# A change to a kernel

A Trainium2 kernel in Tile. Each change is traced through the code before it is run; then its result is given, and at the end why.

## The inputs

From the reference program:

~~~python
D_MODEL = 1024
BATCH = 1
SEQ = 1024
DEPTH = 1
MLA_HEADS = 8
QK_NOPE = 64
QK_ROPE = 32
V_DIM = 64
Q_LORA = 384
KV_LORA = 256
ROPE_BASE = 10000.0
Q_BLOCK = 128
MLA_OUT = MLA_HEADS * V_DIM
RWKV_HEADS = 8
RWKV_HEAD = 64
RWKV_DIM = RWKV_HEADS * RWKV_HEAD
DECAY_LORA = 64
AAA_LORA = 64
GATE_LORA = 128
LNX_EPS = 64e-5
N_DIR = 2
N_BRANCH = 2
MLA_IN = Q_LORA + KV_LORA + QK_ROPE
RWKV_IN = 3 * RWKV_DIM + N_DIR * DECAY_LORA + N_DIR * AAA_LORA + GATE_LORA
GATE_IN = N_BRANCH * D_MODEL
IN_DIM = MLA_IN + RWKV_IN + GATE_IN
N_GROUPS = 4
EXPERTS_PER_GROUP = 8
N_EXPERTS = N_GROUPS * EXPERTS_PER_GROUP
TOP_K = 2
D_EXPERT = 256
MOE_BLOCK = 128
NORM_EPS = 1e-6
DEPTH_2 = 2
N_MIXERS = 2
HEAD_DIM = 64
N_Q_HEADS = D_MODEL // HEAD_DIM
N_KV_HEADS = N_Q_HEADS // 4
GQA_GROUP = N_Q_HEADS // N_KV_HEADS
WINDOW = 128
BLOCK = 128
ROT_DIM = HEAD_DIM // 4
ROPE_THETA = 500000.0
LRU_WIDTH = D_MODEL
LRU_BLOCKS = 4
LRU_BLOCK_W = LRU_WIDTH // LRU_BLOCKS
CONV_WIDTH = 4
def setup_inputs(seed=0):
    out = dict(first_inputs(seed))
    for name, value in second_inputs(seed + 1).items():
        if name != "x":
            out[name + "_2"] = value
    return out
def setup_inputs(seed=0):
    import zlib
    import numpy as np
    out = dict(_drawn_inputs(seed))
    spreads = {}
    factors = {'q_norm_g': 8.0,
     'kv_norm_g': 8.0,
     'k_k': 62.824,
     'lnx_g': 29.592,
     'lnx_b': 29.685,
     'gate_b': 8.0,
     'router_group_b': 23.763,
     'router_expert_b': 27.484,
     'attn_sink_2': 64.0,
     'lru_b_rgate_2': 56.771,
     'lru_b_igate_2': 33.373,
     'w_up': 3.797,
     'a0': 4.512,
     'k_a': 6.872,
     'r_k': 3.189,
     'norm_ffn_g': 6.366}
    for name, (base, spread) in spreads.items():
        noise = np.random.default_rng([zlib.crc32(name.encode()), seed]).standard_normal(out[name].shape)
        drawn = base * np.exp(spread * noise) if base else spread * noise
        out[name] = __import__('jax').numpy.asarray(drawn.astype(out[name].dtype))
    for name, factor in factors.items():
        out[name] = (out[name] * factor).astype(out[name].dtype)
    return out
~~~

## The kernel

This version passes the check below. Parts that the changes do not touch are left out, as marked.

~~~python
from contextlib import ExitStack
import numpy as np
import concourse.bass as bass
import concourse.tile as tile
from concourse import mybir
F32 = mybir.dt.float32
F32R = mybir.dt.float32r
BF16 = mybir.dt.bfloat16
I32 = mybir.dt.int32
AF = mybir.ActivationFunctionType
OP = mybir.AluOpType
AX = mybir.AxisListType
T = 1024
D = 1024
KD = D // 128
NPAIR = 4
CH = 64
# ... lines 18 to 72 left out
def _vectors(i):
    cols, o = [], 0
    def add(name, a):
# ... lines 76 to 79 left out
        cols.append(a)
# ... lines 81 to 92 left out
def arrays(i):
# ... lines 94 to 101 left out
    order = list(range(1536, 1920))
    for p in range(4):
        for s in range(3):
            order += [512 * s + 128 * p + c for c in range(128)]
    idx = [RW0 + c for c in order] + list(range(640))
# ... lines 107 to 121 left out
    for h in range(8):
        n, r, w = wq[:, h, :64], wq[:, h, 64:], wq[:, h, sw]
        hq.append(np.concatenate([r, w, n] if h % 2 else [n, r, w], 1))
# ... lines 125 to 164 left out
    a["w13"] = _chunks(np.concatenate([i["w1"][0], i["w3"][0]], 2))
    a["w2"] = np.ascontiguousarray(i["w2"][0].reshape(32, 2, 128, 1024).transpose(0, 2, 1, 3)).reshape(32, 128, 2048)
    return a
class Prog:
    def __init__(self, tc, A):
        self.tc, self.nc, self.A = tc, tc.nc, A
    def consts(self, pool, temp):
        nc = self.nc
        tiles = []
        for p, n in ((temp, "cstb"), (pool, "cst")):
            t = p.tile([128, self.A[n].shape[1]], F32, name=n)
            nc.sync.dma_start(t, self.A[n])
            tiles.append(t)
# ... lines 178 to 214 left out
    def v(self, name, j=None):
        o, n = VOFF[name]
        if j is None:
            return self.vec[:, o:o + n]
        return self.vec[:, o + j:o + j + 1]
    def split(self, hi, lo, src):
        return self.nc.scalar.activation(hi, src, AF.Copy), self.nc.vector.tensor_sub(lo, src, hi.bitcast(F32))
# ... lines 222 to 233 left out
    def mm3(self, ps, lh, ll, rh, rl, first, last):
        t = self.nc.tensor
        t.matmul(ps, lh, rh, start=first, stop=False)
        t.matmul(ps, lh, rl, start=False, stop=False)
        t.matmul(ps, ll, rh, start=False, stop=last)
    def order(self, later, first):
        self.tc.add_manual_dep(later.ins, first.ins.name, mybir.DependencyInfo(
            mybir.DependencyClass.NoSync, mybir.DependencyReason.DATA), reason="one accumulation at a time")
# ... lines 242 to 264 left out
def s1(P, hpool, wpool, psum, dbg=None):
    nc, A = P.nc, P.A
# ... lines 267 to 281 left out
def z_tile(P, spool, psum, hT, m, use):
    nc = P.nc
    hh, hl = hT
    raw = spool.tile([128, KD, 128], F32, name="w_raw", bufs=1)
    nc.sync.dma_start(raw, P.A["w_in"][m].rearrange("p (k c) -> p k c", c=128))
    wh = spool.tile([128, KD, 128], F32R, name="w_hi")
    wl = spool.tile([128, KD, 128], F32R, name="w_lo")
    P.split(wh, wl, raw)
# ... lines 290 to 295 left out
def phase_a(P, zpool, spool, psum, hT, after=lambda j: None):
# ... lines 297 to 310 left out
    for m in range(37):
# ... lines 312 to 323 left out
        elif m < 20:
# ... lines 325 to 337 left out
            src = pt[:, 0:16].rearrange("p (b o) -> p b o", o=2)[:, :, 0]
            if j in (0, 3):
                nc.vector.tensor_copy(P.sms[:, w], src)
            else:
                nc.vector.tensor_add(P.sms[:, w], P.sms[:, w], src)
# ... lines 343 to 367 left out
class Rwkv:
    def __init__(self, P, pool, big, tmp, pc):
        self.P, self.pool, self.big, self.tmp, self.pc = P, pool, big, tmp, pc
# ... lines 371 to 379 left out
    def own(self, dram, pool, psw):
# ... lines 381 to 387 left out
        for b in range(4):
            t = pool.tile([128, NH, 128], F32, name=f"bd{b}", bufs=1)
            self.P.nc.gpsimd.memset(t, 0.0)
            self.bd.append(t)
    def ps(self, u=None):
        if not isinstance(u, int):
            return (self.pc if u is None else u).tile([128, 2, 512], F32, name="pc")[:, 0]
# ... lines 395 to 400 left out
    def load(self, name, src, g):
        t = self.t(name)
        self.P.nc.sync.dma_start(t, src[:, HT * g:HT * g + HT])
        return t
# ... lines 405 to 407 left out
    def stats(self, src, scale, u=None):
        P, nc, ps = self.P, self.P.nc, self.ps(u)
        for b in range(4):
            nc.tensor.matmul(ps[:, 2 * b:2 * b + 2], src[:, 128 * b:128 * b + 128], P.c("h2"), start=True, stop=True)
# ... lines 412 to 415 left out
        P, nc, ps = self.P, self.P.nc, self.ps(u)
# ... lines 417 to 422 left out
    def keys(self, p, g):
        P, nc, tmp = self.P, self.P.nc, self.tmp
        k = self.load("k", P.zr[3 * p + 1], g)
# ... lines 426 to 435 left out
        P, nc, ps = self.P, self.P.nc, self.ps(0)
# ... lines 437 to 455 left out
    def gram(self, lb, AR, da, mask, dr):
        P, nc = self.P, self.P.nc
        for g in range(2):
# ... lines 459 to 464 left out
            if mask is None:
# ... lines 466 to 469 left out
    def prep(self, p, d, g):
        P, nc, pool, tmp = self.P, self.P.nc, self.pp, self.pp
# ... lines 472 to 492 left out
        W = self.t("t0")
        nc.scalar.activation(W, cum, AF.Exp, scale=-CDEC)
# ... lines 495 to 497 left out
        k = self.load("k", P.zr[3 * p + 1], tg)
        kn = self.load("nkk", P.kn[p], tg)
# ... lines 500 to 505 left out
        r = self.load("r", P.zr[3 * p], tg)
# ... lines 507 to 521 left out
        v = self.load("v", P.zr[3 * p + 2], tg)
# ... lines 523 to 537 left out
    def inverse(self, p):
        P, nc, pool = self.P, self.P.nc, self.pp
# ... lines 540 to 546 left out
        at = lambda u, h, b: slice(32 * u + 16 * h + 8 * b, 32 * u + 16 * h + 8 * b + 8)
        for u in units:
            for h, b in part:
                nc.sync.dma_start(Ld[at(u, h, b)], L[u, rows(h, b), :, 32 * b:32 * b + 32].rearrange("j c t -> c j t"))
# ... lines 551 to 562 left out
        for u in units:
# ... lines 564 to 569 left out
            for x, t in ((0, Xn), (1, XT)):
                for h, b in part:
                    nc.sync.dma_start(t[rows(h, b), :, 32 * b:32 * b + 32], E[at(u, h, b), x].rearrange("c i j -> i c j"))
# ... lines 573 to 584 left out
    def finish(self, p, g, u=None):
        P, nc, tmp = self.P, self.P.nc, self.tmp
        y, y1 = self.load("y0", P.yd[p], g), self.load("y1", P.yd[4 + p], 1 - g)
# ... lines 588 to 600 left out
        ks, k1 = self.load("kds", P.kd[2 * p], g), self.load("kd1", P.kd[2 * p + 1], 1 - g)
        nc.vector.tensor_add(ks, ks, k1[:, ::-1])
        bo = self.load("r", P.zr[3 * p], g)
        v = self.load("v", P.zr[3 * p + 2], g)
        sg = self.load("sgd", P.sgd, g)
# ... lines 606 to 616 left out
def rwkv_chain(P, pool, psum, p):
# ... lines 618 to 621 left out
    def mm(ps, terms):
        last = [None, None]
        n = len(terms(0))
        for x in range(n):
            for u in U2:
                l, r = terms(u)[x]
                for h in range(2):
                    i = nc.tensor.matmul(ps[h2[h], h, 64 * u:64 * u + 64], l[h2[h]], r[h2[h]],
                                         start=(x == 0 and u == 0), stop=(x == n - 1), skip_group_check=True)
                    if last[h] is not None:
                        P.order(i, last[h])
# ... lines 633 to 636 left out
    for c in range(NCH):
# ... lines 638 to 642 left out
        A, Rr = (R[:, :, 128 * o + CH * m:128 * o + CH * m + CH] for m in range(2))
# ... lines 644 to 646 left out
        if S is not None:
# ... lines 648 to 652 left out
        mm(ps, lambda u: ([(A[:, u], S[:, u])] if S is not None else []) + [(LA[:, u], VT[:, u])])
# ... lines 654 to 658 left out
        if c < NCH - 1:
# ... lines 660 to 662 left out
            for h in range(2):
                src = ps[h2[h], h, 0:128].rearrange("p (u t) -> p u t", t=CH)
                if S is None:
                    nc.vector.tensor_copy(Sn[h2[h]], src)
                else:
                    nc.vector.tensor_add(Sn[h2[h]], src, SW[h2[h]])
        ps = pst()
        mm(ps, lambda u: ([(S[:, u], Rr[:, u])] if S is not None else []) + [(VT[:, u], MK[:, u]), (Ut[:, u], MB[:, u])])
# ... lines 671 to 676 left out
def mla(P, dram, pool, psum):
    nc, A = P.nc, P.A
    P.om = [dram.tile([128, T], F32, name=f"om{j}") for j in range(4)]
# ... lines 680 to 707 left out
    def keys(pr):
# ... lines 709 to 722 left out
        for g in range(2):
            ps = psum.tile([128, 4, 128], F32, name="pj", tag="pj")
            for b in range(4):
                bs = slice(128 * (4 * g + b), 128 * (4 * g + b) + 128)
                for k in range(2):
                    i = nc.tensor.matmul(ps[:, b], zk[:, k, bs], wv[:, k], start=(k == 0), stop=(k == 1))
                    if k == 0 and b:
                        P.order(i, last)
# ... lines 731 to 747 left out
    for h in range(8):
# ... lines 749 to 761 left out
            bs = slice(128 * (b % 4), 128 * (b % 4) + 128)
            S = psum.tile([128, 512], F32, name="S", bufs=MS)
            P.mm3(S, qh[:, bs], ql[:, bs], kh[:, s], kl[:, s], True, True)
            nc.vector.reduce_max(m[:, b, q:q + 1], S, axis=AX.X)
            nm = pool.tile([128, 1], F32, name="nm", bufs=4)
            nc.vector.tensor_scalar(nm, m[:, b, q:q + 1], -sc, None, op0=OP.mult)
            p = pool.tile([128, 512], F32, name="p", bufs=3)
            nc.scalar.activation(p, S, AF.Exp, bias=nm, scale=sc, accum_out=rs[:, b, q:q + 1])
            return p
        def flip(p, q):
            pp = psum.tile([128, 4, 128], F32, name="pt", bufs=MT)
            for k in range(4):
                nc.tensor.transpose(pp[:, k], p[:, 128 * k:128 * k + 128], P.c("ident"))
            pt = pool.tile([128, 4, 128], F32, name="pts", bufs=2)
            if q:
                nc.scalar.activation(pt, pp, AF.Copy)
            else:
                nc.vector.tensor_copy(pt, pp)
            return pt
        po = None
        def values(b, q, pt):
            nonlocal po, last
            if q == 0:
                po = psum.tile([128, 2, 64], F32, name="po", tag="pj")
            for k in range(4):
                i = nc.tensor.matmul(po[:, q], pt[:, k], V[:, 4 * q + k, 64 * par:64 * par + 64],
                                     start=(k == 0), stop=(k == 3))
                if q and k == 0:
                    P.order(i, last)
                last = i
            if q:
                nc.vector.tensor_copy(O2[:, b], po)
        last = None
        qq = [None]
        todo = [(b, q) for b in range(8) for q in range(2)]
        ps_, pts = {}, {}
        for n in range(len(todo) + 2):
            if n < len(todo):
                ps_[n] = score(*todo[n])
            if 0 <= n - 1 < len(todo):
                pts[n - 1] = flip(ps_.pop(n - 1), todo[n - 1][1])
            if n >= 2:
                values(*todo[n - 2], pts.pop(n - 2))
            if n == 4:
                nq = queries(h, 1)
            if n == 12 and h < 7:
                if par:
                    Vn = keys(pr + 1)
                nq = queries(h + 1, 0)
        mm = pool.tile([128, 8, 1], F32, name="mm", bufs=2)
        nc.vector.tensor_max(mm[:, :, 0], m[:, :, 0], m[:, :, 1])
        nc.vector.tensor_sub(m, m, mm.to_broadcast([128, 8, 2]))
        nc.scalar.activation(m, m, AF.Exp, scale=sc)
        nc.vector.tensor_mul(rs, rs, m)
        nc.vector.tensor_add(mm[:, :, 0], rs[:, :, 0], rs[:, :, 1])
        nc.vector.reciprocal(mm, mm)
        nc.vector.tensor_mul(m, m, mm.to_broadcast([128, 8, 2]))
        nc.vector.tensor_mul(O2, O2, m[:, :, :, None].to_broadcast([128, 8, 2, 64]))
        nc.vector.tensor_add(O[:, :, 64 * par:64 * par + 64], O2[:, :, 0], O2[:, :, 1])
        if par:
            for g in range(2):
                pp = psum.tile([128, 4, 128], F32, name="pj", tag="pj")
                for k in range(4):
                    nc.tensor.transpose(pp[:, k], O[:, 4 * g + k], P.c("ident"))
                ot = pool.tile([128, 512], F32, name="ot", bufs=1)
                nc.scalar.activation(ot, pp.rearrange("p a t -> p (a t)"), AF.Copy)
# ... lines 828 to 847 stand in the diff
        return tuple(t.rearrange("p (n c) -> p n c", n=n) for t in (hi, lo))
    def hold(self, free, n, act, dve):
        self.late = [()] * free + [(act, dve)] * n
def branch_out(P, W, pools, pb, psum, src, done):
    nc, A = P.nc, P.A
    opool, gpool, pool = pools
    for q in range(2):
        s = slice(512 * q, 512 * q + 512)
        oh = opool.tile([128, 8, 512], F32R, name="oh")
        ol = opool.tile([128, 8, 512], F32R, name="ol")
        for j in range(8):
            o = opool.tile([128, 512], F32, name="oraw", bufs=3)
            nc.sync.dma_start(o, src[j][:, s])
            P.split(oh[:, j], ol[:, j], o)
        mh = pool.tile([128, 8, 512], F32R, name="mh")
        ml = pool.tile([128, 8, 512], F32R, name="ml")
        for m2 in range(4):
            wh, wl = W(A["w_br"][m2], 16)
            for i in range(2):
                m = 2 * m2 + i
                p2 = []
                for br in range(2):
                    ps = pb.tile([128, 512], F32, name=f"br{br}", bufs=1 + br)
                    for k in range(4):
                        kk, x = 4 * br + k, 8 * i + 4 * br + k
                        P.mm3(ps, wh[:, x], wl[:, x], oh[:, kk], ol[:, kk], k == 0, k == 3)
                    p2.append(ps)
                t = []
                for br in range(2):
                    g = gpool.tile([128, 512], F32, name="gate", bufs=6)
                    nc.sync.dma_start(g, P.gt[8 * br + m][:, s])
                    nc.vector.scalar_tensor_tensor(g, g, 1.0, p2[br], op0=OP.add, op1=OP.mult)
                    t.append(g)
                nc.vector.tensor_add(t[0], t[0], t[1])
                nc.scalar.activation(mh[:, m], t[0], AF.Copy, scale=0.5)
                nc.vector.scalar_tensor_tensor(ml[:, m], t[0], 0.5, mh[:, m].bitcast(F32), op0=OP.mult,
                                               op1=OP.subtract)
        xs = []
        for n in range(2):
            w = [W(A["w_out"][2 * n + h], 4) for h in range(2)]
            for b in range(4):
                if n == 0:
                    x = pool.tile([128, D], F32, name="x1", bufs=5)
                    nc.sync.dma_start(x, A["x"][4 * q + b])
                    xs.append(x)
                bs = slice(128 * b, 128 * b + 128)
                ps = psum.tile([128, 512], F32, name="wo", bufs=2)
                for k in range(8):
                    wh, wl = w[k // 4]
                    P.mm3(ps, mh[:, k, bs], ml[:, k, bs], wh[:, k % 4], wl[:, k % 4], k == 0, k == 7)
                x = xs[b][:, 512 * n:512 * n + 512]
                nc.vector.tensor_add(x, x, ps)
                if n == 1:
                    done(4 * q + b, xs[b])
def row_scale(P, pool, x, g, bufs=2):
    nc = P.nc
    ss = pool.tile([128, 1], F32, name="n_ss", bufs=4)
    rs = pool.tile([128, 1], F32, name="n_rs", bufs=4)
    out = pool.tile([128, D], F32, name="n_out", bufs=bufs)
    nc.scalar.activation(out, x, AF.Square, accum_out=ss)
    nc.vector.tensor_scalar(ss, ss, 1.0 / D, 1e-6, op0=OP.mult, op1=OP.add)
    P.rsqrt1(pool, rs, ss)
    nc.vector.scalar_tensor_tensor(out, x, rs, g, op0=OP.mult, op1=OP.mult)
    return out
def transpose_rows(P, psum, x, dst):
# ... lines 913 to 917 left out
class Moe1:
    def __init__(self, P, dram, keep, pool, psum):
        nc, A = P.nc, P.A
        self.P, self.pool, self.psum = P, pool, psum
# ... lines 922 to 936 left out
        P, nc = self.P, self.P.nc
# ... lines 938 to 946 left out
    def first(self, x, m, n, name):
        nc, sm = self.P.nc, self.sm
        oh = sm.tile([128, 8, n], F32, name=name)
        io = self.P.c("iota32")[:, None, 0:n].to_broadcast([128, 8, n])
        bc = lambda a: a[:, :, None].to_broadcast([128, 8, n])
        ix = sm.tile([128, 8], F32, name=name + "_ix")
        nc.vector.tensor_tensor(oh, x, bc(m), op=OP.is_lt)
        nc.vector.scalar_tensor_tensor(oh, oh, 64.0, io, op0=OP.mult, op1=OP.add)
        nc.vector.tensor_reduce(ix, oh, axis=AX.X, op=OP.min)
        nc.vector.tensor_tensor(oh, io, bc(ix), op=OP.is_equal)
        return oh
    def route(self, sm):
        P, nc, self.sm = self.P, self.P.nc, sm
# ... lines 960 to 964 left out
        goh = self.first(lgg, gm, 4, "goh")
# ... lines 966 to 976 left out
        oh0 = self.first(sel, m0, 8, "oh0")
        nc.vector.scalar_tensor_tensor(sel, oh0, -1e30, sel, op0=OP.mult, op1=OP.add)
        nc.vector.reduce_max(m1, sel, axis=AX.X)
        oh1 = self.first(sel, m1, 8, "oh1")
# ... lines 981 to 1011 left out
        nc.vector.tensor_single_scalar(ci, ci, 7, op=OP.arith_shift_right)
        xb, end = sm.tile([128, 32], F32, name="xb"), sm.tile([128, 32], F32, name="xend")
        nc.vector.tensor_scalar(xb, ci, 0.0, None, op0=OP.max)
        nc.vector.tensor_tensor_scan(end, P.c("one32"), xb, 0.0, op0=OP.mult, op1=OP.add)
        le = sm.tile([128, 16, 32], F32, name="le")
        nc.vector.tensor_tensor(le, end[:, None, :].to_broadcast([128, 16, 32]),
                                P.c("iota32")[:, 0:16, None].to_broadcast([128, 16, 32]), op=OP.is_le)
        ov = self.keep.tile([128, 2, 16], F32, name="m_ov")
        nc.vector.reduce_sum(ov[:, 0], le, axis=AX.X)
        nc.vector.tensor_mul(le, le, xb[:, None, :].to_broadcast([128, 16, 32]))
        nc.vector.reduce_sum(ov[:, 1], le, axis=AX.X)
        nc.vector.tensor_sub(ov[:, 1], P.c("iota32")[:, 0:16], ov[:, 1])
        nc.vector.tensor_scalar(ov[:, 1], ov[:, 1], 128.0, 128.0, op0=OP.mult, op1=OP.add)
        nc.vector.tensor_scalar(ov[:, 0], ov[:, 0], 31.0, None, op0=OP.min)
        self.ov = ov
        self.oi = self.keep.tile([1, 8], I32, name="m_oi")
        nc.vector.tensor_copy(self.oi, end[0:1, 31:32].to_broadcast([1, 8]))
    def fetch(self, pm, a1):
        P, nc, pool = self.P, self.P.nc, self.pool
        oh = pool.tile([128, 8, 128], BF16, name="m_oh", bufs=2)
        nc.vector.tensor_tensor(oh, P.iota1[:, None, :].to_broadcast([128, 8, 128]),
                                pm[:, :, None].to_broadcast([128, 8, 128]), op=OP.is_equal)
        ps = self.psum.tile([128, 512], F32, name="mi", bufs=1)
        for b in range(8):
            nc.tensor.matmul(ps[:, 0:6], oh[:, b], a1(b), start=(b == 0), stop=(b == 7))
        e = pool.tile([128, 1], F32, name="m_e", bufs=4)
        nc.vector.tensor_scalar(e, ps[:, 0:1], 0.5, 4096.0, op0=OP.is_lt, op1=OP.mult)
        sums = pool.tile([128, 2], F32, name="m_sums", bufs=4)
        nc.vector.reduce_sum(sums, ps[:, 0:6].rearrange("p (a c) -> p a c", c=3), axis=AX.X)
        ix = pool.tile([128, 1], I32, name="m_ix", bufs=4)
        nc.vector.scalar_tensor_tensor(ix, e, -1.0, sums[:, 0:1], op0=OP.add, op1=OP.add)
        xg = pool.tile([128, D], F32, name="m_xg", bufs=2)
        nc.gpsimd.memset(xg, 0.0)
        nc.gpsimd.indirect_dma_start(out=xg, out_offset=None, in_=self.h2,
                                     in_offset=bass.IndirectOffsetOnAxis(ap=ix[:, :1], axis=0),
                                     bounds_check=T - 1, oob_is_err=False)
        return ix, sums[:, 1:2], split_rows(P, pool, self.psum, xg)
    def expert(self, e):
        return self.fetch(self.pb[:, :, e], lambda b: self.a1[:, b, e])
    def hidden(self, xt, w):
        P, nc, pool = self.P, self.P.nc, self.pool
        xh, xl = xt
        ps = self.psum.tile([128, 512], F32, name="g1", bufs=2)
        for k in range(8):
            wh, wl = w[k // 4]
            P.mm3(ps, xh[:, k], xl[:, k], wh[:, k % 4], wl[:, k % 4], k == 0, k == 7)
        hid = pool.tile([128, 256], F32, name="m_hid", bufs=2)
        nc.scalar.activation(hid, ps[:, 0:256], AF.Silu)
        nc.vector.tensor_mul(hid, hid, ps[:, 256:512])
        return hid
    def output(self, hid, w, ix, gate):
        P, nc, pool = self.P, self.P.nc, self.pool
        pt = self.psum.tile([128, 4, 128], F32, name="th", bufs=1)
        for k in range(2):
            nc.tensor.transpose(pt[:, k], hid[:, 128 * k:128 * k + 128], P.c("ident"))
        hh, hl = (pool.tile([128, 2, 128], F32R, name=n, bufs=2) for n in ("m_hh", "m_hl"))
        P.split(hh, hl, pt[:, 0:2])
        wh, wl = w
        y = pool.tile([128, D], F32, name="m_y", bufs=2)
        for n in range(2):
            ps = self.psum.tile([128, 512], F32, name="g2", bufs=2)
            for k in range(2):
                P.mm3(ps, hh[:, k], hl[:, k], wh[:, 2 * k + n], wl[:, 2 * k + n], k == 0, k == 1)
            nc.scalar.activation(y[:, 512 * n:512 * n + 512], ps, AF.Copy, scale=gate)
        nc.gpsimd.indirect_dma_start(out=self.x1, out_offset=bass.IndirectOffsetOnAxis(ap=ix[:, :1], axis=0),
                                     in_=y, in_offset=None, bounds_check=T - 1, oob_is_err=False,
# ... lines 1078 to 1097 stand in the diff
        ovd = dram.tile([128, 2, 16], F32, name="m_ovd")
        n = nc.values_load(self.oi[0:1, 0:1], min_val=0, max_val=15)
        with P.tc.For_i(0, n, 1) as j:
            nc.sync.dma_start(pmd, self.pm)
            nc.sync.dma_start(a1d, self.a1)
            nc.sync.dma_start(ovd, self.ov)
            o = pool.tile([128, 2], F32, name="o_ov", bufs=1)
            nc.sync.dma_start(o, ovd[:, 0:2, bass.ds(j, 1)].rearrange("p a o -> p (a o)"))
            oe = pool.tile([1, 8], I32, name="o_e", bufs=1)
            nc.vector.tensor_copy(oe, o[0:1, 0:1].to_broadcast([1, 8]))
            e = nc.values_load(oe[0:1, 0:1], min_val=0, max_val=31)
            pm = pool.tile([128, 8], F32, name="o_pm", bufs=1)
            nc.sync.dma_start(pm, pmd[:, :, bass.ds(e, 1)].rearrange("p b o -> p (b o)"))
            a1 = pool.tile([128, 8, 6], BF16, name="o_a1", bufs=1)
            nc.sync.dma_start(a1, a1d[:, :, bass.ds(e, 1)].rearrange("p b o c -> p b (o c)"))
            pb = pool.tile([128, 8], BF16, name="o_pb", bufs=1)
            nc.vector.tensor_scalar(pb, pm, o[:, 1:2], None, op0=OP.subtract)
            ix, gate, xt = self.fetch(pb, lambda b: a1[:, b])
            one = lambda a: a.rearrange("o p c -> (o p) c")
            w13 = A["w13"].rearrange("e j p c -> j e p c")
            w = [W(one(w13[i][bass.ds(e, 1)]), 4) for i in range(2)]
            hid = self.hidden(xt, w)
            self.output(hid, W(one(A["w2"][bass.ds(e, 1)]), 4), ix, gate)
    def combine(self, b):
        x = self.pool.tile([128, D], F32, name="m_x", bufs=6)
        self.P.nc.sync.dma_start(x, self.x1[128 * b:128 * b + 128])
        return x
def split_rows(P, pool, psum, x):
    xh, xl = (pool.tile([128, 8, 128], F32R, name=n, bufs=2) for n in ("xth", "xtl"))
    transpose_rows(P, psum, x, lambda g, ps: P.split(xh[:, 4 * g:4 * g + 4], xl[:, 4 * g:4 * g + 4], ps))
    return xh, xl
class Norm:
    def __init__(self, P, pool, keep, row):
        self.P, self.pool = P, pool
        self.g, self.b = (keep.tile([128, D], F32, name=f"ln_{n}") for n in "gb")
        for i, t in enumerate((self.g, self.b)):
            P.nc.sync.dma_start(t, P.A["rows"][row + i:row + i + 1].to_broadcast([128, D]))
    def __call__(self, x, out):
        P, nc, pool = self.P, self.P.nc, self.pool
        st = pool.tile([128, 2, 6], F32, name="ln_st", bufs=4)
        mv = pool.tile([128, 2], F32, name="ln_mv", bufs=4)
        for i in range(2):
            nc.vector.bn_stats(st[:, i], x[:, 512 * i:512 * i + 512])
        nc.vector.bn_aggr(mv, st)
        ve = pool.tile([128, 3], F32, name="ln_ve", bufs=4)
        nc.vector.tensor_scalar(ve[:, 0:1], mv[:, 1:2], 1e-5, None, op0=OP.add)
        P.rsqrt1(pool, ve[:, 1:2], ve[:, 0:1])
        nc.vector.scalar_tensor_tensor(ve[:, 2:3], mv[:, 0:1], -1.0, ve[:, 1:2], op0=OP.mult, op1=OP.mult)
        nc.scalar.activation(out, x, AF.Identity, scale=ve[:, 1:2], bias=ve[:, 2:3])
        nc.vector.tensor_mul(out, out, self.g)
        nc.vector.tensor_add(out, out, self.b)
def x_parts(pool):
    return tuple(pool.tile([128, 8, 8, 128], F32R, name=n) for n in ("xTh", "xTl"))
def attention(P, W, pool, psums, xT, xpool, qd):
    nc, A = P.nc, P.A
    pss, psum = psums
    xh, xl = xT
    tab = pool.tile([128, 8, 2, 16], F32, name="a_tab")
    nc.sync.dma_start(tab, A["rope2"])
    sink = pool.tile([128, 16], F32, name="a_sink")
    nc.sync.dma_start(sink, A["sink"].to_broadcast([128, 16]))
    nsink = pool.tile([128, 16], F32, name="a_nsink")
    nc.vector.tensor_scalar(nsink, sink, -1.0, None, op0=OP.mult)
    mask = pool.tile([128, 384], F32, name="a_mask")
    nc.sync.dma_start(mask, A["band"])
# ... lines 1163 to 1203 left out
    class Unit:
# ... lines 1205 to 1238 left out
        def values(self, hd, pt):
# ... lines 1240 to 1242 left out
            for k, x in enumerate(self.kb):
                ins = nc.tensor.matmul(self.po[:, hd], pt[:, k], V[:, x, 64 * g:64 * g + 64], start=(k == 0),
                                       stop=(k == len(self.kb) - 1), skip_group_check=True)
                if self.last is not None:
                    P.order(ins, self.last)
# ... lines 1248 to 1261 left out
    for i in range(len(todo) + 5):
# ... lines 1263 to 1267 left out
        if 0 <= i - 1 < len(todo):
            b, n, hd = todo[i - 1]
            pts[i - 1] = unit[b, n].flip(hd, ps.pop(i - 1))
        if 0 <= i - 2 < len(todo):
            b, n, hd = todo[i - 2]
            unit[b, n].values(hd, pts.pop(i - 2))
        if 0 <= i - 5 < len(todo):
            b, n, hd = todo[i - 5]
            if hd == 7:
                unit.pop((b, n)).out()
    return oh, ol
def load_parts(P, xpool, pool, src):
    oh, ol = x_parts(xpool)
    for q in range(2):
        for j in range(8):
            o = pool.tile([128, 4, 128], F32, name="p_o", bufs=3)
            P.nc.sync.dma_start(o, src[j][:, 512 * q:512 * q + 512].rearrange("p (b t) -> p b t", t=128))
# ... lines 1285 to 1298 left out
    P.nc.vector.scalar_tensor_tensor(out, x, ALPHA, ps, op0=OP.mult, op1=OP.add)
class Moe2:
    def __init__(self, P, keep, pool, psum, layer, x, acc):
        nc, A = P.nc, P.A
        self.P, self.pool, self.psum, self.layer, self.x, self.acc = P, pool, psum, layer, x, acc
# ... lines 1304 to 1310 left out
        P, nc, pool = self.P, self.P.nc, self.pool
# ... lines 1312 to 1322 left out
    def select(self, sm):
        P, nc = self.P, self.P.nc
# ... lines 1325 to 1388 left out
        return act, nc.vector.scalar_tensor_tensor(self.pm, before(sel), 1.0, sel, op0=OP.add, op1=OP.mult)
    def fetch(self, e):
        P, nc, pool = self.P, self.P.nc, self.pool
# ... lines 1392 to 1397 left out
        ix = pool.tile([128, 1], I32, name="e_ix", bufs=4)
        sums = pool.tile([128, 2], F32, name="e_sums", bufs=4)
        nc.vector.reduce_sum(sums, ps[:, 0:6].rearrange("p (a c) -> p a c", c=3), axis=AX.X)
        nc.vector.tensor_copy(ix, sums[:, 0:1])
        xg = pool.tile([128, D], F32, name="e_xg", bufs=2)
        nc.gpsimd.indirect_dma_start(out=xg, out_offset=None, in_=self.x,
                                     in_offset=bass.IndirectOffsetOnAxis(ap=ix[:, :1], axis=0))
        return ix, sums[:, 1:2], split_rows(P, pool, self.psum, xg)
    def hidden(self, xt, wsrc, W, h):
        P, nc, pool = self.P, self.P.nc, self.pool
        xh, xl = xt
        pp = []
        for part in range(2):
# ... lines 1411 to 1416 left out
            pp.append(ps)
        hid = pool.tile([128, 512], F32, name="e_hid", bufs=2)
        nc.scalar.activation(hid, pp[0], AF.Silu)
        nc.vector.tensor_mul(hid, hid, pp[1])
        return hid
    def flip(self, hid):
        P, nc, pool = self.P, self.P.nc, self.pool
        pt = self.psum.tile([128, 4, 128], F32, name="tr", bufs=2)
        for k in range(4):
            nc.tensor.transpose(pt[:, k], hid[:, 128 * k:128 * k + 128], P.c("ident"))
# ... lines 1427 to 1429 left out
    def output(self, hT, wsrc, W, ix, gate):
        P, nc, pool = self.P, self.P.nc, self.pool
        y = pool.tile([128, D], F32, name="e_y", bufs=2)
        for n in range(2):
            ps = self.psum.tile([128, 512], F32, name="g2", bufs=2)
            for q in range(2):
                wh, wl = W(wsrc[2 * n + q], 4)
                hh, hl = hT[q]
                for k in range(4):
                    P.mm3(ps, hh[:, k], hl[:, k], wh[:, k], wl[:, k], q + k == 0, q + k == 4)
            nc.scalar.activation(y[:, 512 * n:512 * n + 512], ps, AF.Copy, scale=gate)
        nc.gpsimd.indirect_dma_start(out=self.acc, out_offset=bass.IndirectOffsetOnAxis(ap=ix[:, :1], axis=0),
                                     in_=y, in_offset=None, compute_op=OP.add)
    def experts(self, W):
        gu, dn = self.P.A["w_gu"][self.layer], self.P.A["w_dn"][self.layer]
        nxt = self.fetch(0)
        for e in range(16):
            ix, gate, xt = nxt
# ... lines 1448 to 1452 left out
            self.output(hT, dn[e], W, ix, gate)
def lru(P, W, pool, psz, psg, xT, ho):
    nc, A = P.nc, P.A
# ... lines 1456 to 1489 left out
    for n in range(4):
        w = W(A["lru_in"][2 * n], 16)
        xc, ch, cl = [], [], []
        for i in range(2):
# ... lines 1494 to 1506 left out
            xc.append(c)
            ch.append(h)
            cl.append(l)
        wg = W(A["lru_g"][n], 16)
        wi = W(A["lru_in"][2 * n + 1], 16)
        for i in range(2):
            m = 2 * n + i
            gate = []
            av, uv, qv = [], [], []
            for d in range(2):
                v = 8 * d + m
                act = []
                for g in range(2):
                    ps = psg.tile([128, 2, 512], F32, name="lg", bufs=2)
                    for k in range(2):
                        x = ((d * 2 + g) * 2 + k) * 2 + i
                        for q in range(2):
                            s = slice(512 * q, 512 * q + 512)
                            P.mm3(ps[:, q], wg[0][:, x], wg[1][:, x], ch[k][:, s], cl[k][:, s], k == 0, k == 1)
                    o = new("l_ri", 3)
                    nc.scalar.activation(o, ps.rearrange("p q t -> p (q t)"), AF.Tanh,
                                         bias=hb[:, 16 * g + v:16 * g + v + 1], scale=0.5)
                    act.append(o)
                r, ig = act
                a = new("l_a", 2)
                nc.scalar.activation(a, r, AF.Exp, scale=ns[:, v:v + 1], bias=ns[:, v:v + 1])
                nc.scalar.activation(r, r, AF.Tanh, scale=sp[:, v:v + 1], bias=sp[:, v:v + 1])
                a2 = new("l_a2", 2)
                nc.scalar.activation(a2, a, AF.Square)
                nc.vector.scalar_tensor_tensor(a2, a2, 1.0, r, op0=OP.add, op1=OP.mult)
                nc.vector.scalar_tensor_tensor(ig, ig, 1.0, xc[i], op0=OP.add, op1=OP.mult)
                av.append(a)
                qv.append(a2)
                uv.append(ig)
            for d in range(2):
                nc.scalar.activation(qv[d], qv[d], AF.Sqrt)
                e = 0 if d == 0 else T - 1
                nc.vector.memset(qv[d][:, e:e + 1], 1.0)
                nc.vector.scalar_tensor_tensor(uv[d], uv[d], 0.5, qv[d], op0=OP.mult, op1=OP.mult)
                rv = (lambda x: x) if d == 0 else (lambda x: x[:, ::-1])
                nc.vector.tensor_tensor_scan(rv(qv[d]), rv(av[d]), rv(uv[d]), 0.0, op0=OP.mult, op1=OP.add)
            nc.vector.tensor_add(qv[0], qv[0], qv[1])
            ge = new("l_ge", 2)
            nc.scalar.activation(ge, project(wi, i), AF.Gelu_apprx_tanh)
            nc.vector.tensor_mul(qv[0], qv[0], ge)
            nc.sync.dma_start(ho[m], qv[0])
def program(nc, tc, A, out):
    P = Prog(tc, A)
    PS, DR = bass.MemoryType.PSUM, bass.MemoryType.DRAM
    def pools(es):
        return lambda name, bufs=1, **k: es.enter_context(
            tc.tile_pool(name=name, bufs=bufs, reuse_waits="tile", **k))
    with ExitStack() as es:
        pool = pools(es)
        dram = es.enter_context(tc.tile_pool(name="dram", bufs=1, space=DR))
        cp = pool("const")
        orw = [dram.tile([128, T], F32, name=f"orw{j}") for j in range(4)]
        with ExitStack() as e:
            P.consts(cp, pools(e)("constb", side="right"))
            branches(P, dram, orw)
        W = Stream(P, pool("raw", 2), pool("parts", 3))
        with ExitStack() as e:
            p = pools(e)
            mk = p("m1keep")
            with ExitStack() as e2:
                p2 = pools(e2)
                s4, pb, ps = [p2(f"s4{x}") for x in "ogx"], p2("psb", space=PS), p2("ps4", space=PS)
                M = Moe1(P, dram, mk, p2("m1rows"), ps)
# ... lines 1575 to 1581 stand in the diff
                W.less()
            xs = [dram.tile([T, D], F32, name=f"xs{l}") for l in range(2)]
            ao = [dram.tile([128, T], F32, name=f"ao{j}") for j in range(8)]
            xe = ExitStack()
            xp = pools(xe)("xT", side="right")
            xT = x_parts(xp)
            with ExitStack() as e2:
                p2 = pools(e2)
                M.pool, ps = p2("m1c", side="right"), p2("psc", space=PS, side="right")
                nc.sync.dma_start(M.g, A["rows"][1:2].to_broadcast([128, D]))
                for b in range(8):
                    x = row_scale(P, M.pool, M.combine(b), M.g, 4)
                    to_columns(P, ps, x, xT, b, xs[0])
        for layer in range(2):
            src = xs[layer]
            w_o = A["lru_out" if layer else "w_o"]
            xm, acc, yd = (dram.tile([T, D], F32, name=f"{n}{layer}") for n in ("xm", "acc", "yd"))
            rows = lambda t, b: t[128 * b:128 * b + 128]
            with ExitStack() as e:
                p = pools(e)
                if layer == 0:
                    qd = dram.tile([16, 128, 2, 4, 128], F32, name="qd")
                    ap, psq = p("att"), p("psq", space=PS, side="right")
                    o = attention(P, W, ap, (p("pss", space=PS), p("psa", space=PS)), xT, xp, qd)
                    def spill(n, b, ps):
                        s = slice(512 * n, 512 * n + 512)
                        x = ap.tile([128, 512], F32, name="p_xh", bufs=2)
                        nc.sync.dma_start(x, rows(src, b)[:, s])
                        residual(P, x, x, ps)
                        nc.sync.dma_start(rows(yd, b)[:, s], x)
                    project_out(P, W, o, psq, 0, w_o, spill)
                else:
                    lru(P, W, p("lru"), p("psz", space=PS), p("psg", space=PS), xT, ao)
            with ExitStack() as e:
                p = pools(e)
                M = Moe2(P, p("m2keep"), None, None, layer, xm, acc)
                with ExitStack() as e2:
                    p2 = pools(e2)
                    M.pool, M.psum = p2("m2rows"), p2("psr", space=PS)
                    norm = Norm(P, M.pool, M.pool, 2 + 4 * layer)
                    ys = {}
                    def done(b):
                        x = M.pool.tile([128, D], F32, name="ln_o", bufs=2)
                        norm(ys.pop(b), x)
                        M.rows(b, x)
                    def direct(n, b, ps):
                        s = slice(512 * n, 512 * n + 512)
                        if n == 0:
                            ys[b] = M.pool.tile([128, D], F32, name="p_x", bufs=5)
                            nc.sync.dma_start(ys[b], rows(src, b))
                        residual(P, ys[b][:, s], ys[b][:, s], ps)
                        if n:
                            done(b)
                    if layer == 0:
                        for b in range(4):
                            ys[b] = M.pool.tile([128, D], F32, name="p_x", bufs=5)
                            nc.sync.dma_start(ys[b], rows(yd, b))
                            done(b)
                    else:
                        o = load_parts(P, xp, M.pool, ao)
                        project_out(P, W, o, M.psum, 0, w_o, direct)
                    project_out(P, W, o, M.psum, 1, w_o, direct)
# ... lines 1644 to 1651 stand in the diff
                    M.experts(W)
                    W.less()
                with ExitStack() as e2:
                    p2 = pools(e2)
                    if layer == 0:
                        xe = ExitStack()
                        xp = pools(xe)("xT", side="right")
                        xT = x_parts(xp)
                    fp, ps = p2("m2f", side="right"), p2("psf", space=PS, side="right")
                    norm = Norm(P, fp, fp, 4 + 4 * layer)
                    for b in range(8):
                        y, x = (fp.tile([128, D], F32, name=n, bufs=4) for n in ("f_y", "f_x"))
                        nc.sync.dma_start(y, acc[128 * b:128 * b + 128])
                        norm(y, x)
                        if layer == 0:
                            to_columns(P, ps, x, xT, b, xs[1])
                        else:
                            nc.sync.dma_start(out[b], x)
def to_columns(P, psum, x, xT, b, rows):
    P.nc.sync.dma_start(rows[128 * b:128 * b + 128], x)
    transpose_rows(P, psum, x, lambda g, ps: P.split(xT[0][:, b, 4 * g:4 * g + 4], xT[1][:, b, 4 * g:4 * g + 4], ps))
def branches(P, dram, orw):
    nc, tc = P.nc, P.tc
    PS = bass.MemoryType.PSUM
    def pools(e):
        return lambda name, bufs=1, **k: e.enter_context(
            tc.tile_pool(name=name, bufs=bufs, reuse_waits="tile", **k))
    with ExitStack() as e:
        right = pools(e)
        p = lambda name, bufs=1, **k: right(name, bufs, side="right", **k)
        P.keep(p("keep"), dram)
        ch, pc = p("ch"), p("pc", space=PS)
        R = Rwkv(P, p("rp"), p("big"), p("tmp", 1), pc)
        def after(m):
            if m in (5, 8, 11, 14):
                j = (m - 5) // 3
                for g in range(2):
                    R.keys(j, g)
                if j:
                    pair(j - 1)
            if m == 16:
                pair(3)
                R.inverse(3)
                finish(0, 0)
                own.close()
                R.big, pc3 = p("fin"), p("pc3", space=PS)
                rwkv_chain(P, p("ch3"), pc3, 3)
                finish(1)
                finish(2)
                finish(3, pc3)
        def pair(j):
            for g in range(2):
                for d in range(2):
                    R.prep(j, d, g)
                    if (g, d) == (0, 0) and j:
                        R.inverse(j - 1)
                        rwkv_chain(P, ch, pc, j - 1)
        def finish(j, u=None):
            for g in range(2):
                nc.sync.dma_start(orw[j][:, HT * g:HT * g + HT], R.finish(j, g, u))
        own = ExitStack()
        po = pools(own)
        R.own(dram, po("prep", side="right"), [po(f"pw{i}", n, space=PS, side="right") for i, n in enumerate(PW)])
        with ExitStack() as e2:
            p2 = pools(e2)
            zps, hp = p2("zps", 2, space=PS), p2("hp")
            with tc.tile_pool(name="s1p", bufs=1) as sp1:
                hT = s1(P, hp, sp1, zps)
            phase_a(P, p2("zp", 2), p2("sp", 2), zps, hT, after)
        with ExitStack() as e2:
            p2 = pools(e2)
            mla(P, dram, p2("ml"), p2("m1", space=PS))
def kernel(**inputs):
# ... lines 1725 to 1728 left out
    A = {k[3:]: nc.dram_tensor(k, v.shape, mybir.dt.from_np(v.dtype), kind="ExternalInput").ap()
# ... lines 1730 to 1735 left out
~~~

## The check

Each version is built for the chip and then run in the instruction-level simulator with its race detector on. The run must end, and the outputs must be finite and agree with the reference within bounds. A version can fail by a data race, a semaphore race, a deadlock, NaN or inf, wrong values, a read of memory that it has not written, or a refusal by the build. The simulator fills memory that was never written with NaN and refuses most reads of bytes that still belong to an earlier tile. Tile gives a tile its slot at its first write; tiles of one tag take their slots in the order in which the code first writes them, while other ready work may be reordered; a deadlock over slots is found when the kernel is built.

## Change 1, to the kernel above

~~~diff
--- before.py
+++ after.py
@@ -828,20 +828,22 @@
                 nc.sync.dma_start(P.om[pr][:, 512 * g:512 * g + 512], ot)
 class Stream:
     def __init__(self, P, raw, parts):
-        self.P, self.raw, self.parts, self.n, self.late = P, [raw], [parts], 0, []
-    def more(self, raw, parts):
-        self.raw.append(raw)
-        self.parts.append(parts)
+        self.P, self.pools, self.parts, self.n, self.late = P, [raw, raw], parts, 0, []
+    def more(self, raw, n):
+        self.pools += [raw] * n
+        self.n = 2
     def less(self):
-        self.raw.pop()
-        self.parts.pop()
-    def __call__(self, src, n):
-        i = self.n % len(self.raw)
+        self.pools = self.pools[0:2]
+    def load(self, src):
+        raw = self.pools[self.n % len(self.pools)].tile([128, 2048], F32, name="wraw")
         self.n += 1
-        raw = self.raw[i].tile([128, 2048], F32, name="wraw")
         self.P.nc.sync.dma_start(raw, src)
-        hi = self.parts[i].tile([128, 2048], F32R, name="whi")
-        lo = self.parts[i].tile([128, 2048], F32R, name="wlo")
+        return raw
+    def __call__(self, src, n, raw=None):
+        if raw is None:
+            raw = self.load(src)
+        hi = self.parts.tile([128, 2048], F32R, name="whi")
+        lo = self.parts.tile([128, 2048], F32R, name="wlo")
         parts = self.P.split(hi, lo, raw)
         for i, first in zip(parts, self.late.pop(0) if self.late else ()):
             self.P.order(i, first)
@@ -1078,20 +1080,25 @@
                                      compute_op=OP.add)
     def experts(self, W, dram):
         A = self.P.A
-        first = lambda e: [W(A["w13"][e, j], 4) for j in range(2)]
-        w, f, h = first(0), {0: self.expert(0)}, {}
+        f, h = {0: self.expert(0)}, {}
+        order = [("w13", 0, 0), ("w13", 0, 1)]
+        for e in range(1, 4):
+            order += [("w13", e, 0), ("w13", e, 1), ("w2", e - 1, None)]
+        at = lambda n, e, j: A[n][e] if j is None else A[n][e, j]
+        early = {o: W.load(at(*o)) for o in order[0:7]}
+        get = lambda *o: W(at(*o), 4, early.pop(o, None))
+        first = lambda e: [get("w13", e, j) for j in range(2)]
         self.overflow(W, dram)
         for e in range(33):
             if e < 32:
-                if e:
-                    w = first(e)
+                w = first(e)
                 if e < 31:
                     f[e + 1] = self.expert(e + 1)
                 ix, gate, xt = f.pop(e)
                 h[e] = (self.hidden(xt, w), ix, gate)
             if e:
                 hid, ix, gate = h.pop(e - 1)
-                self.output(hid, W(A["w2"][e - 1], 4), ix, gate)
+                self.output(hid, get("w2", e - 1, None), ix, gate)
     def overflow(self, W, dram):
         P, nc, pool, A = self.P, self.P.nc, self.pool, self.P.A
         pmd, a1d = dram.tile([128, 8, 32], F32, name="m_pmd"), dram.tile([128, 8, 32, 6], BF16, name="m_a1d")
@@ -1575,7 +1582,7 @@
                 branch_out(P, W, s4, pb, ps, P.om + orw, M.rows)
             with ExitStack() as e2:
                 p2 = pools(e2)
-                W.more(p2("raw2", 2), p2("parts2", 3))
+                W.more(p2("raw2", 8), 8)
                 M.pool, M.psum = p2("m1"), p2("psm1", space=PS)
                 M.route(p2("m1sm"))
                 M.experts(W, dram)
@@ -1644,8 +1651,8 @@
                     xe.close()
                     xe = ExitStack()
                     xw = pools(xe)
-                    W.more(xw("raw2", 2, side="right"), xw("parts2", 3, side="right"))
-                    W.hold(2, 8, *M.select(p2("m2sm")))
+                    W.more(xw("raw2", 8, side="right"), 8)
+                    W.hold(0, 8, *M.select(p2("m2sm")))
                 with xe, ExitStack() as e2:
                     p2 = pools(e2)
                     M.pool, M.psum = p2("m2"), p2("psm2", space=PS)
~~~

### Trace

1. The hunks, in order.
- `Stream`: `self.pools = [raw, raw]`, and one `parts` pool instead of a list. `more(raw, n)` appends `raw` n times and sets `self.n = 2`. `less` cuts back to two entries. `load` is split out of `__call__`, which now accepts a loaded `raw`. Tags: `wraw`, `whi`, `wlo`.
- `Moe1.experts`: seven raw loads go ahead of `overflow`, and `w = first(0)` moves behind it.
- Moe1 pools: `raw2` grows from 2 to 8 buffers and `parts2` goes away.
- Moe2 pools: the same on the right side, and `W.hold(2, 8, ...)` becomes `W.hold(0, 8, ...)`.

2. Space. A `[128, 2048]` F32 tile takes 8192 bytes per partition. Before, `raw2` took 2 x 8 = 16 KiB and `parts2` took 3 x 2 tags x 8 = 48 KiB, 64 KiB together. After, `raw2` takes 8 x 8 = 64 KiB. The footprint is equal at both sites, so the growth is zero. The base pools `raw` (2) and `parts` (3) keep their sizes.

3. Which slot does each load take? With n = 2 after `more` there are ten entries: indices 0 and 1 are `raw`, 2 to 9 are `raw2`. The early loads use n = 2..8, so seven `raw2` tiles. Overflow traces its body once with three `W` calls: n = 9 is the eighth `raw2` tile, n = 10 and 11 are index 0 and 1, the two `raw` slots. After the loop the next load is n = 12, index 2, the ninth `raw2` tile. Until that point every tile of the region has a slot of its own, seven held plus one for the loop.

4. Do the keys agree? `order` is (w13,0,0), (w13,0,1), (w13,1,0), (w13,1,1), (w2,0), (w13,2,0), (w13,2,1), then (w2,1) and on; `[0:7]` ends at (w13,2,1). Consumption: e=0 takes w13 0; e=1 takes w13 1, then `get("w2", 0, None)`; e=2 takes w13 2, then w2 1, which `early.pop(o, None)` returns as None, so it loads. `get(*o)` builds the same tuples as `order`. `at` yields `A["w13"][e, j]` and `A["w2"][e]`, the former operands. The lambda has its own parameter `e`, so the later loop variable does not leak in. At e=32 `first` is not called and w2 31 is loaded. Every weight reaches its own expert.

5. Can the slots of `raw2` deadlock? The ninth tile, w2 1, needs one free slot. By then the code has already emitted the splits of the early tiles, the last of them w13 2 1, and the loop's tile is finished. A split needs its raw DMA and a `parts` slot, neither of which waits on the ninth tile. Then n = 12..19 fill `raw2`, n = 20 and 21 fill `raw`, and n = 22 returns to `raw2`. Each load is followed at once by its split, so every wait points backwards. This closes on `if raw is None: raw = self.load(src)` standing just before the split.

6. Are three `parts` slots enough, where six existed? In Moe1 trip e, `first(e)` takes two, `hidden` reads both, then `get("w2", ...)` takes the third. In trip e+1, w13's first half takes the slot released by `hidden(e)`, an earlier matmul. The second takes the other. No later instruction frees what an earlier one needs. At e=0 there is no w2, and at e=1 the third slot is still free for the first half.

7. Overflow with three slots. Its `w` list takes two and its `output` one: exactly three. Would anything hold a part across the loop? The old `w = first(0)` did; now `first(0)` runs after `self.overflow(W, dram)`, so none is held. Branch_out's w_out parts are released by its own matmuls before. Inside the body no fourth part is requested, so the loop fits.

8. Moe2. `output` calls `W(wsrc[2 * n + q], 4)` and finishes its matmuls before the next call, so one part is live, two with overlap. `hidden` has its calls in lines 1411 to 1416, which are left out; what shows is a `for part in range(2)` loop with one `pp.append(ps)` per trip, and nothing printed demands more than three at once. `lru` holds w, wg and wi, but there it ran on a single three-slot pool before as well, after `less`; that site's capacity is unaltered.

9. Early DMAs across a dynamic loop. Seven transfers are issued before `For_i` and are consumed after it. Does the loop's semaphore reset lose them? The back edge is a drain, an all-engine barrier, a reset and a barrier, and Tile takes each split's dependency on its early load from the tile's access history. The code attaches no semaphore of its own, so a missing wait could only come from the builder. The Trainium skill's DMA page says that only the full increment of 16 means landed and that two DMAs in flight sharing one semaphore need care; those waits are Tile's here, and nothing printed bypasses it. This is a residual risk, not a visible fault.

10. Do the loop's writes touch the seven held tiles? Their release comes after the splits beyond the loop, so their slots are not free in the body. The loop's `wraw` tiles are the eighth `raw2` slot and the two `raw` slots. A second trip rewrites these same bytes behind the back-edge barrier. The weight reads overlap only other reads of DRAM inputs.

11. `hold(0, 8, ...)`. `late` now holds eight pairs at once, so the first eight splits follow `act` and `dve` of `select`. The pair is an activation and a vector instruction, matched by `zip` with ScalarE's copy and VectorE's subtract, so each edge is on one engine. Does `select` need any of these splits? It is called, as the argument, before its layer's `M.experts` call; its source reads routing data. There is no cycle. Eight entries are popped by the first expert's loads, and an empty list gives `()`.

12. `less` and lifetimes. Moe1's `raw2` belongs to `e2`, and `W.less()` stands inside it. Moe2's belongs to `xe`, and `W.less()` stands inside `with xe, ExitStack()`. So no entry of `self.pools` outlives its pool. In `more` the list is back to two entries each time, so n = 2 starts at `raw2`. Between phases `n % 2` picks the same `raw` pool either way.

13. Are the operands legal? `split` still gets F32 `raw` and F32R `hi`, `lo`; the shape is unchanged. `load` writes the whole tile before any read. `pools[...]` has length 2 outside `more`, so no index misses.

14. Weighing. No order, slot, key or space fault shows. The riskiest new access is the split of an early tile after the overflow loop; `early.pop(o, None)` hands it the very tile that `load` wrote, so Tile tracks the dependency. Remaining doubt lies in the left-out lines of Moe2's `hidden` and in DMAs outstanding over `For_i`. The forecast is that the version passes.

Verdict before the run: it passes the check (chance of passing: 82 in 100).

### Result

The version passed the check.

## Why change 1 passed

A near version deadlocked:

~~~text
DeadlockException: Deadlock detected!
Tile wraw_15454 (needed by I-15455, InstDMACopy from kernel.py::840) is waiting for a slot of tag 'wraw' (without tag= or offset=, a tile's tag is its name) of pool 'raw' (bufs=2); all of that tag's slots are held by wraw_15115, wraw_15121.
Tile whi_14867 (needed by I-14788, BassTileLoopBlock from kernel.py::1098) is waiting for a slot of tag 'whi' (without tag= or offset=, a tile's tag is its name) of pool 'parts' (bufs=3); only 2 of that tag's slots are held (by whi_14723, whi_14729), but this control-flow block can't start until as many are free as its body uses.
[cut]
~~~

From that version to this one:

~~~diff
--- before.py
+++ after.py
@@ -835,8 +835,12 @@
     def less(self):
         self.pools = self.pools[0:2]
-    def __call__(self, src, n):
+    def load(self, src):
         raw = self.pools[self.n % len(self.pools)].tile([128, 2048], F32, name="wraw")
         self.n += 1
         self.P.nc.sync.dma_start(raw, src)
+        return raw
+    def __call__(self, src, n, raw=None):
+        if raw is None:
+            raw = self.load(src)
         hi = self.parts.tile([128, 2048], F32R, name="whi")
         lo = self.parts.tile([128, 2048], F32R, name="wlo")
@@ -1077,11 +1081,16 @@
     def experts(self, W, dram):
         A = self.P.A
-        first = lambda e: [W(A["w13"][e, j], 4) for j in range(2)]
-        w, f, h = first(0), {0: self.expert(0)}, {}
+        f, h = {0: self.expert(0)}, {}
+        order = [("w13", 0, 0), ("w13", 0, 1)]
+        for e in range(1, 4):
+            order += [("w13", e, 0), ("w13", e, 1), ("w2", e - 1, None)]
+        at = lambda n, e, j: A[n][e] if j is None else A[n][e, j]
+        early = {o: W.load(at(*o)) for o in order[0:7]}
+        get = lambda *o: W(at(*o), 4, early.pop(o, None))
+        first = lambda e: [get("w13", e, j) for j in range(2)]
         self.overflow(W, dram)
         for e in range(33):
             if e < 32:
-                if e:
-                    w = first(e)
+                w = first(e)
                 if e < 31:
                     f[e + 1] = self.expert(e + 1)
@@ -1090,5 +1099,5 @@
             if e:
                 hid, ix, gate = h.pop(e - 1)
-                self.output(hid, W(A["w2"][e - 1], 4), ix, gate)
+                self.output(hid, get("w2", e - 1, None), ix, gate)
     def overflow(self, W, dram):
         P, nc, pool, A = self.P, self.P.nc, self.pool, self.P.A
~~~

The riskiest place is the `For_i` in `overflow`. The message states it for this loop: this control-flow block cannot start until as many slots of the tag are free as its body uses.

The printed body calls `W` three times, so it needs three `whi` slots, and `parts` has exactly three. In the near version `w, f, h = first(0), ...` split two tiles before the loop and used them after it. The message fits this: `whi_14723` and `whi_14729` are held, and `whi_14867` of the loop block cannot get its slot. The two holders are likely the tiles of `first(0)`; the message does not name their lines. The wait on `wraw_15454` is likely downstream of the blocked loop.

Here `early = {o: W.load(at(*o)) for o in order[0:7]}` loads only raw tiles before the loop, and `w = first(e)` follows `self.overflow(W, dram)`, so no part is held across it. Raw slots fit too: seven of `raw2`'s eight are held, and the body takes one there and two of `raw`.

In the kernel before change 1, `first(0)` also stood ahead of the loop, but `parts` and `parts2` alternated: one part was held in each three-slot pool, and the body took at most two from either.

On a chip. No chip run of this version is shown, and a pass in the simulator leaves that open.

The trace in hindsight. The forecast was right. Step 7 decided it: the body takes exactly three parts, and the old `w = first(0)` would have held some across the loop. Steps 3 and 10 add the raw count: seven held plus one makes eight in `raw2`, with two in `raw`. 

Steps 8 and 11 rest on left-out lines: the calls of `W` in Moe2's `hidden`, what `select` reads, and that the first expert pops all eight entries of `late`. The pass shows, for the build and the simulator, that none of these broke the kernel; for loads outstanding over `For_i` it does so only as far as the loop ran. Whether the loop made any trip is not shown.

To carry over. When pools are merged or prefetch is moved ahead of a `For_i`, count, for each tag with slots held across the loop by tiles that its body does not use, those slots plus all that its body uses, and compare the sum with `bufs`.
